# A change to a kernel

A Trainium2 kernel in raw Bass. Each change is traced through the code before it is run; then its result is given, and at the end why.

## The inputs

From the reference program:

~~~python
D_MODEL = 1024
BATCH = 1
SEQ = 256
DEPTH = 2
GRID_W = 64
CTX_LEN = 256
EPS = 1e-6
POOL_WIDTH = 512
POOL_WINDOWS = (2, 4, 8, 16)
POOL_GROUP = POOL_WIDTH // len(POOL_WINDOWS)
HY_WIDTH = 512
HY_EMB = 33
HY_BANDS = (HY_EMB - 1) // 2
HY_FILTER_HIDDEN = 64
MLA_HEADS = 8
QK_NOPE = 64
QK_ROPE = 32
QK_DIM = QK_NOPE + QK_ROPE
V_HEAD = 64
Q_LORA = 384
KV_LORA = 256
MLA_SCALE = QK_DIM ** -0.5
ROPE_BASE = 10000.0
Q_BLOCK = 128
D_FF = 4 * D_MODEL
N_BRANCH = 3
N_MOD = 6
OFF_POOL = 0
OFF_HY = OFF_POOL + POOL_WIDTH
OFF_Q = OFF_HY + 3 * HY_WIDTH
OFF_KV = OFF_Q + Q_LORA
OFF_GATE = OFF_KV + KV_LORA + QK_ROPE
D_IN = OFF_GATE + N_BRANCH * D_MODEL
kernel_name = 'hybrid_pool_hyena_mla_prefix_dit'
~~~

The reference program's inputs, by name, type and shape:

~~~text
x: float32 [1, 256, 1024]
c: float32 [1, 1024]
ctx: float32 [1, 256, 1024]
c_ctx: float32 [1024]
w_mod: float32 [2, 1024, 6144]
b_mod: float32 [2, 6144]
norm1_g: float32 [2, 1024]
norm2_g: float32 [2, 1024]
w_in: float32 [2, 1024, 5792]
pool_w: float32 [2, 4, 128, 128]
pool_scale: float32 [2, 512]
pool_out: float32 [2, 512, 1024]
hy_conv_w: float32 [2, 3, 1536]
hy_conv_b: float32 [2, 1536]
hy_f_w1: float32 [2, 33, 64]
hy_f_b1: float32 [2, 64]
hy_f_freq1: float32 [2, 64]
hy_f_w2: float32 [2, 64, 64]
hy_f_b2: float32 [2, 64]
hy_f_freq2: float32 [2, 64]
hy_f_w3: float32 [2, 64, 1024]
hy_decay: float32 [2, 2, 512]
hy_bias: float32 [2, 512]
hy_out: float32 [2, 512, 1024]
q_norm_g: float32 [2, 384]
w_uq: float32 [2, 384, 768]
kv_norm_g: float32 [2, 256]
w_ukv: float32 [2, 256, 1024]
w_o: float32 [2, 512, 1024]
w_out: float32 [2, 1024, 1024]
w_ff1: float32 [2, 1024, 4096]
w_ff2: float32 [2, 4096, 1024]
final_g: float32 [1024]
~~~

## The kernel

This version passes the check below. Parts that the changes do not touch are left out, as marked.

~~~python
import numpy as np
import concourse.bass as bass
from concourse import mybir
from contextlib import ExitStack
D = 1024
KB = D // 128
GATE_PARTS = {"c0": 0, "c1": 4, "a0": 0, "a1": 2, "a2": 4, "b0": 0, "b1": 3, "b2": 6}
B_PARTS = ("b0", "b1", "b2")
SEQ = 256
CTX = 256
T = SEQ + CTX
DEPTH = 2
EPS = 1e-6
POOL_WINDOWS = (2, 4, 8, 16)
HY = 512
HYB = HY // 128
# ... lines 17 to 19 left out
NOPE = 64
ROPE = 32
QK = NOPE + ROPE
VH = 64
QL = 384
QB = QL // 128
KVL = 256
# ... lines 27 to 30 left out
OFF_HY = 512
OFF_Q = OFF_HY + 3 * HY
OFF_KV = OFF_Q + QL
OFF_GATE = OFF_KV + KVL + ROPE
VECTORS = 6
GROUPS = DEPTH * VECTORS
SLOTS = 4
AHEAD = 3
MOD_FIRST = 2 * KB
PAIR_SLOTS = 4
WAVE = 4
WAVE_BANKS = (2, 3, 0, 1)
MOD_SLOTS = 2
MOD_COLS = D // 4
PAD = 8
NFREQ = 2 * SEQ // 2
SHIFT = 48
ROOM = 64
def _phases():
    out = []
# ... lines 51 to 57 stand in the diff
            ("uq", "MMM"), ("ukv", "MM"), ("gate_c1", "MMMM"),
            ("wo", with_mods("MMmmMMmm")),
            ("pool", with_mods("MMmmMMmm")),
            ("gate_a0", with_mods("MMmm")), ("gate_a1", with_mods("MMmm")), ("pool_w", "M"),
# ... lines 62 to 70 stand in the diff
BANKS_OF = {"wo": 2, "pool_out": 2, "hy_out": 2, "ff2a": 0.5, "ff2b": 0.5, "uq": 2, "ukv": 4, "pool_w": 4}
class Phase:
    def __init__(self, layer, name, pattern, g0, act0, dve0, part0):
        self.layer, self.name = layer, name
        self.g0, self.act0, self.dve0, self.part0 = g0, act0, dve0, part0
        self.per_unit = max(1, BANKS_OF.get(name, 1))
        self.mains = pattern.count("M")
# ... lines 78 to 86 stand in the diff
        j = -1
        for kind in pattern:
            if kind == "M":
                j += 1
                order.append(("main", p.g0 + j))
# ... lines 92 to 102 stand in the diff
        if name in BY_ACT:
            act += p.results
        else:
# ... lines 106 to 111 stand in the diff
    for kind, i in order:
        if kind == "main":
# ... lines 114 to 126 stand in the diff
_COLS, _AT = {}, 0
for _name, _n in [("c", 2 * KB), ("gain", 4 * KB * 2), ("final_g", KB), ("pool_scale", DEPTH * 4),
                  ("conv_w", DEPTH * 3 * 3 * HYB), ("conv_b", DEPTH * 3 * HYB), ("hy_bias", DEPTH * HYB),
                  ("q_g", DEPTH * QB), ("kv_g", DEPTH * KVB), ("b_mod", GROUPS * KB * 2),
                  ("f_b", 2), ("f_freq", 2), ("neg_t", 2), ("not_first", 2), ("eps", 1)]:
    _COLS[_name] = (_AT, _n)
# ... lines 133 to 143 left out
def backbone(nc, x_in, units_in, pairs_in, mod_units_in, params_in, consts_in, fwd_in, inv_in, counts_in, emb_in, f_w12_in,
# ... lines 145 to 147 left out
    ctx = ExitStack()
    with ctx:
        def alloc(scope, name, shape, dt=F):
            return scope.enter_context(nc.sbuf_tensor(name, [128, *shape], dt))
        def by_layer(scope, name, blocks, shifts):
            room = alloc(scope, name, (blocks * T + ROOM,), R)
            return [room[:, at:at + blocks * T].rearrange("p (k t) -> p k t", t=T) for at in shifts]
        def sem(name):
            return ctx.enter_context(nc.semaphore(name))
        def sems(name, n=DEPTH):
            return [sem(f"{name}_{i}") for i in range(n)]
# ... lines 159 to 169 left out
        mods = alloc(ctx, "mods", (GROUPS, KB, 2))
        mod_rows = alloc(ctx, "mod_rows", (MOD_COLS,))
        mod_ring = alloc(ctx, "mod_ring", (MOD_SLOTS, 1024))
# ... lines 173 to 176 left out
        f_rl1 = alloc(ctx, "f_rl1", (DEPTH, HYB))
        f_bias = alloc(ctx, "f_bias", (DEPTH, HYB))
        def param(name, *shape):
            at, n = _COLS[name]
            v = params[:, at:at + n]
# ... lines 182 to 189 left out
        conv_w = param("conv_w", DEPTH, 3, 3 * HYB)
        conv_b = param("conv_b", DEPTH, 3 * HYB)
        hy_bias = param("hy_bias", DEPTH, HYB)
        q_g = param("q_g", DEPTH, QB)
        kv_g = param("kv_g", DEPTH, KVB)
        b_mod = param("b_mod", GROUPS, KB, 2)
# ... lines 196 to 201 left out
        KBYTE = 256
        alloc(ctx, "pad", (32,))
        with ExitStack() as s:
            lat_sq = alloc(s, "lat_sq", (QB + KVB, T))
            alloc(s, "pad_a1", (6 * KBYTE,))
# ... lines 207 to 222 left out
            f_even = [alloc(s, "f_even", (2, HY)), mod_ring[:, 0, :].rearrange("p (a b) -> p a b", b=HY)]
            f_odd = [alloc(s, "f_odd", (2, HY)), mod_ring[:, 1, :].rearrange("p (a b) -> p a b", b=HY)]
            filt0 = alloc(s, "filt0", (FILT,))
            decay = alloc(s, "decay", (2 * HY,))
        with ExitStack() as s:
            pairs_0 = alloc(s, "pairs_0", (2, KB, 256))
            alloc(s, "pad_p", (16 * KBYTE,))
            pairs_1 = alloc(s, "pairs_1", (KB, 256))
        pair_slots = [pairs_0[:, 0, :, :], pairs_0[:, 1, :, :], pairs_1[:, :, :],
                      mod_ring[:, :, :].rearrange("p a b -> p (a b)").rearrange("p (k c) -> p k c", c=256)]
        with ExitStack() as s:
            alloc(s, "pad_n", (16 * KBYTE,))
            normed = alloc(s, "normed", (KB, T))
        with ExitStack() as s:
            alloc(s, "pad_r", (40 * KBYTE,))
            q_pe = alloc(s, "q_pe", (2, T))
            k_pe = alloc(s, "k_pe", (T,))
        with ExitStack() as s:
# ... lines 241 to 251 left out
        with ExitStack() as s:
            alloc(s, "pad_c", (16 * KBYTE,))
            y = alloc(s, "y", (KB, T))
            alloc(s, "pad_d", (16 * KBYTE + 2 * ROOM,))
# ... lines 256 to 261 left out
        with ExitStack() as s:
            alloc(s, "pad_e", (32 * KBYTE,))
            z_t = alloc(s, "z_t", (T // 128, HY))
            alloc(s, "pad_f", (4 * KBYTE + 2 * ROOM,))
            spec_tmp = alloc(s, "spec_tmp", (2, HY))
            x0 = alloc(s, "x0", (HYB, T))
            z = alloc(s, "z", (HYB, T))
# ... lines 269 to 272 left out
            conv_v = sq[:, 0, :]
            mixh_of, mixl_of = ([v.rearrange("p a b -> p (a b)").rearrange("p (s c t) -> p s c t", s=2, t=SEQ) for v in at]
                                for at in (fh_of, fl_of))
            mix = sq[:, :, :].rearrange("p a b -> p (a b)").rearrange("p (c t) -> p c t", t=SEQ)
        with ExitStack() as s:
            hid_h_of = by_layer(s, "hid_h", 16, (0, SHIFT))
# ... lines 279 to 284 stand in the diff
        params_in_s, consts_in_s, h_in_s = sem("params_loaded"), sem("consts_loaded"), sems("h_loaded", 4)
        sine_in_s, f_w3_in_s, ftab_in_s = sem("sine_inputs_loaded"), sem("f_w3_loaded"), sem("ftab_loaded")
        decay_in_s = sems("decay_loaded")
        unit_loaded = sems("unit_loaded", SLOTS)
        hi_ready, lo_ready = sem("weight_hi_ready"), sem("weight_lo_ready")
        unit_done = sem("unit_multiplied")
        part_done = sem("part_multiplied")
        act_bank_free = sem("act_bank_free")
        dve_bank_free = sem("dve_bank_free")
        pair_loaded = sems("pair_loaded", PAIR_SLOTS)
        pair_done, pair_copied, pair_turned = sem("pair_multiplied"), sem("pair_rows_copied"), sem("pair_rows_turned")
        pair_added, pair_ready = sem("pair_added"), sem("pair_ready")
# ... lines 297 to 302 stand in the diff
        mod_ready = sem("mod_ready")
        silu_sig, silu_clear, silu_ready = (sem(n) for n in ("silu_sig", "silu_clear", "silu_ready"))
        h_squared, squares_added, sumsq_ready = sem("h_squared"), sem("squares_added"), sem("sumsq_ready")
        last_squared = sem("last_block_squared")
        std_ready, rstd_ready = sem("std_ready"), sem("rstd_ready")
        normed_dve, normed_pool = sem("normed_by_vector"), sem("normed_by_gpsimd")
        x_hi, x_split = sem("x_hi_ready"), sem("x_split")
        dve_step = sem("dve_step")
        pool_step = sem("pool_step")
        act_step = sem("act_step")
        f_pre, f_arg_ready, f_sin = sem("f_pre"), sem("f_arg_ready"), sem("f_sin")
        f_env, f_parts, f_abs, f_summed = (sem(n) for n in ("f_env", "f_parts", "f_abs", "f_summed"))
        f_saved = [sems("f_saved_0", 5), sems("f_saved_1", 1) * 5]
        f_taps, f_weighted, f_l1, f_l1_ready = sem("f_taps"), sem("f_weighted"), sem("f_l1"), sem("f_l1_ready")
        f_spec, f_copied = sem("f_spec"), sem("f_copied")
        lat_sq_ready = sems("lat_sq_ready")
        lat_sumsq, lat_std, lat_rstd = sems("lat_sumsq"), sems("lat_std"), sems("lat_rstd")
        kpe_rotated, kpe_ready, kpe_spread = sem("kpe_rotated"), sem("kpe_ready"), sems("kpe_spread")
# ... lines 321 to 327 stand in the diff
        pads_clear, pool_hi = sems("pads_clear"), sems("pool_hi")
        tables_loaded, conv_mid, zv_ready, z_transposed, z_copied = (sems(n) for n in ("tables_loaded", "conv_mid", "zv_ready", "z_transposed", "z_copied"))
        z_spec, z_cross, spec_ready, conv_done, hy_mixed, hy_hi, hy_ready = (sems(n) for n in ("z_spec", "z_cross", "spec_ready", "conv_done", "hy_mixed", "hy_hi", "hy_ready"))
        spec_tmp_ready = sems("spec_tmp_ready")
        relu2_ready, hid_hi, hid_ready = sem("relu2_ready"), sem("hid_hi"), sem("hid_ready")
        out_stored = sem("out_stored")
        def streams(layer):
            return [(0, slice(0, SEQ)), (1, slice(SEQ, T))] if layer == 0 else [(0, slice(0, SEQ))]
        def drained(layer, name, count=None):
# ... lines 337 to 344 stand in the diff
            engine.wait_ge(mod_ready, count - MOD_FIRST // KB)
        def unit_width(g):
            return UNIT_WIDTHS.get(g, 1024)
        def wait_result(engine, p, j, i):
            if i == p.per_unit - 1:
                engine.wait_ge(unit_done, p.g0 + j + 1)
# ... lines 351 to 365 left out
        def await_normed(engine, v, m):
            if v < 2 * DEPTH:
                engine.wait_ge(normed_dve, KB * v + m + 1)
            elif m in BY_POOL:
                engine.wait_ge(normed_pool, BY_POOL.index(m) + 1)
# ... lines 371 to 378 left out
        def _(sp):
            sp.dma_start(params[:, :], params_in).then_inc(params_in_s, 16)
            for c in range(4):
                sp.dma_start(h[:, 2 * c:2 * c + 2, :], x_in[:, 2 * c:2 * c + 2, :]).then_inc(h_in_s[c], 16)
            for kind, i in LOADS:
                if kind == "main":
                    if i >= SLOTS:
                        sp.wait_ge(lo_ready, i - SLOTS + 1)
                    n = unit_width(i)
                    sp.dma_start(raw[:, i % SLOTS, 0:n], units_in[i, :, 0:n]).then_inc(unit_loaded[i % SLOTS], 16)
                elif kind == "pair":
                    if i >= PAIR_SLOTS:
# ... lines 391 to 398 stand in the diff
                    sp.dma_start(buffer, mod_units_in[i - MOD_FIRST]).then_inc(loaded, 16)
            for m in BY_POOL[-1], KB - 2:
                await_normed(sp, 2 * DEPTH, m)
            sp.dma_start(out, h[:, :, 0:SEQ]).then_inc(out_stored, 16)
            sp.wait_ge(out_stored, 16)
        @block.gpsimd
        def _(pool):
# ... lines 406 to 474 left out
            for layer in range(DEPTH):
# ... lines 476 to 482 left out
                pool.wait_ge(o_ready[layer], HEADS // 2 * ns)
# ... lines 484 to 488 left out
                for g, w in enumerate(POOL_WINDOWS):
# ... lines 490 to 499 left out
                    at = PAD - w // 2
                    mean = sums[:, (g + 1) % 2, 0:ns, 0:SEQ]
                    chained(pool.tensor_tensor(mean, src[:, :, at:at + SEQ], counts[:, g, 0:ns, :], ALU.mult))
# ... lines 503 to 518 left out
                add_branch(layer, "hy_out")
                squares(2 * layer + 1, layer, "w_out")
                squares(2 * layer + 2, layer, "ff2b")
# ... lines 522 to 524 left out
        def _(act):
# ... lines 526 to 529 left out
                act.wait_ge(act_step, steps[0])
            def split(g):
                if g >= UNITS:
                    return
                if g >= SLOTS:
                    act.wait_ge(unit_done, g - SLOTS + 1)
                act.wait_ge(unit_loaded[g % SLOTS], 16 * (g // SLOTS + 1))
# ... lines 537 to 547 stand in the diff
                act.activation(dst, src, ACT.Copy).then_inc(signal, 1)
            def std(v):
                n = NORM_T[v]
                if v:
                    act.wait_ge(dve_bank_free, drained((v - 1) // 2, "w_out" if v % 2 else "ff2b"))
                    act.wait_ge(squares_added, added_before(v + 1))
                    act.activation(sq[:, 1, 0:n], h[:, KB - 1, 0:n], ACT.Square).then_inc(last_squared, 1)
# ... lines 555 to 577 left out
            def gates(layer, b):
                p = PHASES[layer, "gate_" + b]
                n = width(layer)
                m0 = GATE_PARTS[b]
                for j in range(p.mains):
                    split(p.g0 + j + AHEAD)
                    act.wait_ge(unit_done, p.g0 + j + 1)
                    act.activation(sig[:, m0 + j, 0:n], ps[:, (p.act0 + j) % 2, 0:n], ACT.Sigmoid).then_inc(act_bank_free, 1)
                    mod_events(p, j)
            def straight(layer, name):
                p = PHASES[layer, name]
                for j in range(p.mains):
                    split(p.g0 + j + AHEAD)
                    yield j, p
                    mod_events(p, j)
# ... lines 593 to 628 left out
            for g in range(2, WAVE):
                split(g)
            for m in range(KB):
# ... lines 632 to 637 left out
                elif m == 1:
                    filter_envelope(0)
                elif m == 4:
# ... lines 641 to 645 left out
            split(WAVE)
# ... lines 647 to 649 left out
            split(WAVE + 1)
# ... lines 651 to 653 left out
            split(WAVE + 2)
            filter_copy(0, 3)
            split(WAVE + 3)
            lat_square(0, 4, 2 + (PHASES[0, "kv"].dve0 + 1) % 2, 4, T)
            filter_copy(0, 4)
            filter_absolutes(1)
            split(2 * WAVE)
            for i in range(5):
                filter_copy(1, i)
            for layer in range(DEPTH):
                n = width(layer)
                ns = n // SEQ
                if layer:
                    i = 0
                    for name, nt in (("q", n), ("kv", T)):
                        for j, p in straight(layer, name):
                            lat_square(layer, i, 2 + (p.dve0 + j) % 2, p.g0 + j, nt)
# ... lines 671 to 698 left out
                for jb, (hd, s) in enumerate(jobs):
# ... lines 700 to 702 left out
                    if jb >= 3:
                        act.wait_ge(pv_done[layer], (jb - 1) // 2)
                    for half in range(2 if jobs[jb][1] == 0 else 1):
                        act.activation(probs_t[jb % 3][:, 2 * half:2 * half + 2, :],
                                       ps[:, 6 + half, :].rearrange("p (k q) -> p k q", q=SEQ), ACT.Copy).then_inc(pt_act[layer], 1)
                for _ in straight(layer, "wo"):
                    pass
                for j, p in straight(layer, "pool"):
                    act.wait_ge(unit_done, p.g0 + j + 1)
# ... lines 712 to 727 left out
                for j, p in straight(layer, "hy"):
                    third, i = divmod(j, HYB)
                    act.wait_ge(unit_done, p.g0 + j + 1)
# ... lines 731 to 740 left out
                for s, b in enumerate(B_PARTS):
                    gates(layer, b)
                    if s < ns:
                        for c in range(HYB):
                            hi_copy(mixh_of[layer][:, s, c, :], mix[:, c, :], hy_mixed[layer], HYB * s + c + 1, hy_hi[layer])
                def y_hi_copy(m):
                    hi_copy(xh_of[layer][:, m, 0:n], y[:, m, 0:n], y_added[layer], KB + m + 1, y_hi[layer])
                for j, p in straight(layer, "hy_out"):
# ... lines 749 to 753 left out
                for _ in straight(layer, "w_out"):
                    pass
                norm(2 * layer + 1)
                for half in "ab":
# ... lines 758 to 761 left out
                    for j, p in straight(layer, "ff1" + half):
                        act.wait_ge(unit_done, p.g0 + j + 1)
# ... lines 764 to 772 left out
        def _(dve):
# ... lines 774 to 784 left out
            def mod_events(p, j):
                for what, v in p.after[j]:
                    if what == "turn":
                        add_mod(v)
            def add_mod(v):
                dve.wait_ge(mod_turned, v + 1 - MOD_FIRST // KB)
# ... lines 791 to 793 left out
            def loop(layer, name, drain=None):
                p = PHASES[layer, name]
                for j in range(p.mains):
                    split(p.g0 + j + AHEAD)
                    if drain is not None:
                        drain(p, j)
                    mod_events(p, j)
            def straight(layer, name):
                p = PHASES[layer, name]
                first_bank = 0 if name in BY_ACT else 2
                r0 = p.act0 if name in BY_ACT else p.dve0
                for j in range(p.mains):
                    split(p.g0 + j + AHEAD)
# ... lines 807 to 809 left out
                    mod_events(p, j)
# ... lines 811 to 822 left out
            def norm(v):
                shift = VECTORS * (v // 2) + 3 * (v % 2)
                vectors_ready(dve, shift + 2)
# ... lines 826 to 868 left out
            def filter_l1(f):
                dve.wait_ge(f_l1, f + 1)
                src = ps[:, 5, 64 + HYB * f:64 + HYB * (f + 1)]
# ... lines 872 to 894 left out
            for g in range(2, WAVE):
                split(g)
            for m in range(KB):
# ... lines 898 to 904 left out
                elif m >= 2:
# ... lines 906 to 908 left out
            for layer in range(DEPTH):
# ... lines 910 to 916 left out
                if layer == 0:
                    for i in range(WAVE):
                        latent(i, WAVE_BANKS[i])
                        split(WAVE + i)
                    latent(WAVE, 2 + (PHASES[0, "kv"].dve0 + 1) % 2)
                    filter_l1(0)
                    split(2 * WAVE)
                    dve.wait_ge(unit_done, PHASES[0, "kpe"].g0 + 1)
                    dve.tensor_copy(k_pe_raw[0:ROPE, :], ps[0:ROPE, 2 + PHASES[0, "kpe"].dve0 % 2, :]).then_inc(dve_bank_free, 1)
# ... lines 926 to 998 left out
                def outputs(jb):
                    hd, s = jobs[jb]
                    if hd % 2:
                        pair = jb // 2
                        dve.wait_ge(pv_done[layer], pair + 1)
# ... lines 1004 to 1006 left out
                        dve.tensor_tensor(fl_of[layer][:, hd // 2, t], src, fh_of[layer][:, hd // 2, t].bitcast(F), ALU.subtract)\
                           .then_inc(o_ready[layer], 1)
# ... lines 1009 to 1020 left out
                def branch_out(name, b):
                    first = {"c": 0, "a": 0, "b": KB}[b]
                    for j, i, p, bank in straight(layer, name):
                        m = 2 * j + i
                        dve.wait_ge(act_bank_free, gate_drained(layer, b, m))
                        if b != "c" and first + m >= 2:
                            dve.wait_ge(y_added[layer], first + m - 1)
# ... lines 1028 to 1052 left out
                def hy_unit(third, i):
                    p = PHASES[layer, "hy"]
                    j = third * HYB + i
                    split(p.g0 + j + AHEAD)
# ... lines 1057 to 1066 left out
                    mod_events(p, j)
                for third in range(3):
                    for i in range(HYB):
# ... lines 1070 to 1073 left out
                def spectra_product(s):
                    dve.wait_ge(z_spec[layer], 4 * (s + 1))
                    if s:
                        dve.wait_ge(conv_done[layer], HYB * s)
# ... lines 1078 to 1085 left out
                def mixed(s):
                    t = slice(s * SEQ, (s + 1) * SEQ)
                    def lo(c):
                        dve.wait_ge(hy_hi[layer], HYB * s + c + 1)
                        dve.tensor_tensor(mixl_of[layer][:, s, c, :], mix[:, c, :], mixh_of[layer][:, s, c, :].bitcast(F), ALU.subtract).then_inc(hy_ready[layer], 1)
                    if s:
                        dve.wait_ge(hy_ready[layer], HYB * s)
                    for c in range(HYB):
                        dve.wait_ge(conv_done[layer], HYB * s + c // 2 * 2 + 2)
                        chained(dve.scalar_tensor_tensor(mix[:, c, :], z[:, c, t], f_bias[:, layer, c:c + 1],
                                                         ps[:, 2 + c // 2, c % 2 * SEQ:(c % 2 + 1) * SEQ], ALU.mult, ALU.add))
                        dve.scalar_tensor_tensor(mix[:, c, :], mix[:, c, :], f_rl1[:, layer, c:c + 1], x0[:, c, t],
                                                 ALU.mult, ALU.mult).then_inc(hy_mixed[layer], 1)
                        if c:
                            lo(c - 1)
                    lo(HYB - 1)
                for s, b in enumerate(B_PARTS):
# ... lines 1103 to 1107 left out
                branch_out("hy_out", "b")
                def residual(gate):
                    def drain(p, j, m):
                        bank = 2 + (p.dve0 + m) % 2
                        dve.wait_ge(unit_done, p.g0 + j + 1)
# ... lines 1113 to 1125 left out
                vectors_ready(dve, VECTORS * layer + 3)
                loop(layer, "w_out", each_unit(residual(VECTORS * layer + 2)))
                norm(2 * layer + 1)
                for half in "ab":
                    r0 = 16 * (2 * layer + (half == "b"))
                    def square(p, j, r0=r0):
                        dve.wait_ge(hid_ready, r0 + j + 1)
# ... lines 1133 to 1137 left out
                        if j == p.mains - 1:
                            hidden_lo(j)
                    def hidden_lo(i, r0=r0):
                        dve.wait_ge(hid_hi, r0 + i + 1)
                        dve.tensor_tensor(hid_l_of[layer][:, i, 0:n], relu2[:, i % 2, 0:n],
                                          hid_h_of[layer][:, i, 0:n].bitcast(F), ALU.subtract).then_inc(hid_ready, 1)
                    if layer == 0 and half == "a":
                        dve.memset(small[:, 2:3], 0.0).then_inc(hid_ready, 2)
                        dve.memset(small[:, 3:4], 0.0).then_inc(relu2_ready, 2)
                    loop(layer, "ff1" + half, square)
                    vectors_ready(dve, VECTORS * layer + 6)
# ... lines 1149 to 1154 left out
        def _(pe):
            def three(dst, w_h, w_l, m_h, m_l, first, last):
                pe.matmul(dst, w_h, m_h, start=first, stop=False)
                pe.matmul(dst, w_h, m_l, start=False, stop=False)
                return pe.matmul(dst, w_l, m_h, start=False, stop=last)
            def cols(slot, at, n=128):
                return wh[:, slot, at:at + n], wl[:, slot, at:at + n]
            def blocks(dst, slot, mh, ml, n, k0=0, count=KB, first=True, last=True, at=0, ready=None):
                for k in range(count):
                    if ready:
                        pe.wait_ge(ready[0], ready[1] + k + 1)
                    if any(mh is v for v in mixh_of):
# ... lines 1167 to 1169 left out
                    mm = three(dst, *cols(slot, at + 128 * k), *moving, first and k == 0, last and k == count - 1)
                return mm
            def mod_unit(i):
                v, k = divmod(i, KB)
                if k == 0 and v >= 4:
                    vectors_ready(pe, v - 1)
# ... lines 1176 to 1179 left out
                                   buffer[:, j * MOD_COLS:(j + 1) * MOD_COLS], start=k == 0, stop=k == KB - 1)
                mm.then_inc(mod_done, 1)
            def turn_mod(v):
                pe.wait_ge(mod_copied, v + 1 - MOD_FIRST // KB)
                for b in range(2):
                    mm = pe.matmul(ps[:, mod_bank(v), MOD_COLS + 8 * b:MOD_COLS + 8 * b + 8], mod_rows[:, b * 128:(b + 1) * 128],
# ... lines 1186 to 1195 stand in the diff
                if m >= 2:
                    pe.wait_ge(pair_added, m - 1)
                for r in range(2):
                    for j in range(4):
                        mm = pe.matmul(ps[32 * j:32 * j + 32, 4 + m % 2, 0:256], silu_wide[:, 4 * r + j, :],
                                       pair_slots[m % PAIR_SLOTS][:, 4 * r + j, :], start=r == 0, stop=r == 1)
# ... lines 1202 to 1208 left out
            def wave_step(layer, k, units, n, ready):
                pe.wait_ge(ready[0], ready[1] + k + 1)
                for g, bank in units:
# ... lines 1212 to 1216 left out
            def wave(layer, units, n, ready):
                for k in range(KB):
                    wave_step(layer, k, units, n, ready)
            def loop(layer, name, main, j0=0):
                p = PHASES[layer, name]
                for j in range(j0, p.mains):
                    pe.wait_ge(lo_ready, p.g0 + j + 1)
                    main(p, j)
                    mod_events(p, j)
            def straight(layer, name):
                p = PHASES[layer, name]
                for j in range(p.mains):
                    pe.wait_ge(lo_ready, p.g0 + j + 1)
                    yield j, p, (p.g0 + j) % SLOTS
                    mod_events(p, j)
# ... lines 1232 to 1245 left out
            def gates(layer, b):
                n = width(layer)
                def main(p, j):
                    bank = act_bank(p, j)
                    blocks(ps[:, bank, 0:n], (p.g0 + j) % SLOTS, xh_of[layer], xl_of[layer], n).then_inc(unit_done, 1)
                loop(layer, "gate_" + b, main)
# ... lines 1252 to 1260 left out
            def filter_spectrum(f, i):
                part, at = [(f_even[f], 0), (f_even[f], 128), (f_odd[f], 2 * NFREQ), (f_odd[f], NFREQ + 128),
# ... lines 1263 to 1268 left out
                for tb in range(2):
                    mm = pe.matmul(ps[:, 7 - o % 2, :], ftab0[:, tb, at:at + 128], part[:, tb, :], start=tb == 0, stop=tb == 1)
                mm.then_inc(f_spec, 1)
            def filter_l1(f):
# ... lines 1273 to 1275 left out
                for c in range(HYB):
                    mm = pe.matmul(ps[:, 5, 64 + HYB * f + c:65 + HYB * f + c], envelope[:, f, 0, c * 128:(c + 1) * 128], ones[:, 0:1],
# ... lines 1278 to 1282 left out
            def warm(count):
                for _ in range(count):
# ... lines 1285 to 1300 left out
            first = [(g, WAVE_BANKS[g]) for g in range(WAVE)]
            for m in range(KB):
                if m + 1 < KB:
                    turn_pair(m + 1)
                wave_step(0, m, first, T, (x_split, 0))
# ... lines 1306 to 1314 left out
            def first_kv():
                p = PHASES[0, "kv"]
                pe.wait_ge(lo_ready, p.g0 + 2)
                bank = dve_bank(p, 1)
                blocks(ps[:, bank, :], (p.g0 + 1) % SLOTS, xh_of[0], xl_of[0], T).then_inc(unit_done, 1)
            def key_pe(layer):
                for j, p, slot in straight(layer, "kpe"):
                    bank = dve_bank(p, j)
                    for k in range(KB):
                        mm = three(ps[0:ROPE, bank, :], *cols(slot, k * ROPE, ROPE), xh_of[layer][:, k, :], xl_of[layer][:, k, :], k == 0, k == KB - 1)
# ... lines 1325 to 1338 left out
            pe.wait_ge(f_copied, 5 * DEPTH)
            pe.wait_ge(dve_bank_free, drained(0, "kv"))
            for layer in range(DEPTH):
                n = width(layer)
                ns = n // SEQ
                if layer:
# ... lines 1345 to 1358 stand in the diff
                        mm = pe.matmul(ps[:, bank, 0:nt], ones, lat_sq[:, first + k, 0:nt], start=k == 0, stop=k == count - 1)
                    mm.then_inc(lat_sumsq[layer], 1)
                for tb in range(T // 128):
                    for k in range(KVB):
                        mm = pe.matmul(ps[:, 7, tb:tb + 1], lat_sq[:, QB + k, tb * 128:(tb + 1) * 128], ones[:, 0:1],
                                       start=k == 0, stop=k == KVB - 1)
# ... lines 1365 to 1369 left out
                for j, p, slot in straight(layer, "uq"):
                    for i in range(2):
                        bank = dve_bank(p, 2 * j + i)
                        blocks(ps[:, bank, 0:n], slot, cqh, cql, n, count=QB, at=i * QL).then_inc((part_done, unit_done)[i], 1)
# ... lines 1374 to 1379 left out
                for j, p, slot in straight(layer, "ukv"):
                    for i in range(4):
                        bank = dve_bank(p, 4 * j + i)
                        if j == 0:
                            mm = blocks(ps[:, bank, :], slot, ckh, ckl, T, count=KVB, at=i * KVL)
                        else:
                            t = slice(128 * i, 128 * i + 128)
                            for k in range(KVB):
                                w_h, w_l = cols(slot, k * 512, 512)
# ... lines 1389 to 1401 left out
                def transposes(jb):
                    keys = T if jobs[jb][1] == 0 else CTX
                    pe.wait_ge(probs_ready[layer], 2 * jb + 2)
                    if jb:
                        pe.wait_ge(pt_act[layer], copies(jb))
                    for kb in range(keys // 128):
                        for qb in range(2):
                            at = (kb % 2) * SEQ + qb * 128
                            mm = pe.transpose(ps[:, 6 + kb // 2, at:at + 128], probs[:, 2 * (jb % 2) + qb, kb * 128:(kb + 1) * 128], ident)
                    mm.then_inc(transposed[layer], 1)
                def weighted_values(pair):
# ... lines 1413 to 1415 left out
                    if pair >= 2:
                        pe.wait_ge(o_ready[layer], pair - 1)
                    pe.wait_ge(pt_act[layer], copies(jb + 1))
# ... lines 1419 to 1423 left out
                    mm.then_inc(pv_done[layer], 1)
                def copies(jb):
                    return 2 * min(jb, HEADS) + max(jb - HEADS, 0)
                pe.wait_ge(q_ready, layer + 1)
                if ns == 2:
                    pe.wait_ge(q_ctx_ready, HEADS)
# ... lines 1430 to 1436 stand in the diff
                for jb in range(len(jobs)):
                    if jb + 2 < len(jobs):
                        scores(jb + 2)
                    transposes(jb)
                    if jb >= 2 and jb % 2 == 0:
                        weighted_values(jb // 2 - 1)
                weighted_values(len(jobs) // 2 - 1)
                def branch_out(name, ready, before):
                    mh, ml = (mixh_of[layer], mixl_of[layer]) if name == "hy_out" else (fh_of[layer], fl_of[layer])
                    for j, p, slot in straight(layer, name):
                        for i in range(2):
                            bank = dve_bank(p, 2 * j + i)
                            blocks(ps[:, bank, 0:n], slot, mh, ml, n, count=4, at=512 * i,
                                   ready=None if j + i else (ready, before)).then_inc((part_done, unit_done)[i], 1)
                branch_out("wo", o_ready[layer], HEADS // 2 * (ns - 1))
                for j, p, slot in straight(layer, "pool"):
                    bank = act_bank(p, j)
                    blocks(ps[:, bank, 0:n], slot, xh_of[layer], xl_of[layer], n).then_inc(unit_done, 1)
                gates(layer, "a0")
                gates(layer, "a1")
                for j, p, slot in straight(layer, "pool_w"):
                    for g in range(4):
                        pe.wait_ge(u_split[layer], g + 1)
                        bank = dve_bank(p, g)
                        three(ps[:, bank, 0:n], *cols(slot, 128 * g), uh[:, g, 0:n], ul[:, g, 0:n], True, True)\
# ... lines 1462 to 1464 left out
                def hy_main(p, j):
                    bank = dve_bank(p, j)
                    blocks(ps[:, bank, 0:n], (p.g0 + j) % SLOTS, xh_of[layer], xl_of[layer], n).then_inc(unit_done, 1)
                loop(layer, "hy", hy_main)
                pe.wait_ge(zv_ready[layer], HYB)
                for tb in range(2 * ns):
                    if tb >= 2:
                        pe.wait_ge(z_copied[layer], tb - 1)
                    for c in range(HYB):
                        mm = pe.transpose(ps[:, 6 + tb % 2, c * 128:(c + 1) * 128], z[:, c, tb * 128:(tb + 1) * 128], ident)
# ... lines 1475 to 1481 stand in the diff
                        pe.wait_ge(spec_tmp_ready[layer], 4 * s)
                        pe.wait_ge(z_cross[layer], 4 * s)
                    for i, at in enumerate((0, 128, NFREQ, NFREQ + 128)):
                        for tb in range(2):
                            mm = pe.matmul(ps[:, 4 + i, :], ftab[:, tb, at:at + 128], z_t[:, 2 * s + tb, :],
                                           start=tb == 0, stop=tb == 1)
                        mm.then_inc(z_spec[layer], 1)
                def inverse(s):
                    pe.wait_ge(spec_ready[layer], 4 * s + 4)
                    if s:
                        pe.wait_ge(hy_mixed[layer], HYB * s)
                    for c in range(HYB):
# ... lines 1494 to 1497 left out
                for s, b in enumerate(B_PARTS):
# ... lines 1499 to 1502 left out
                        inverse(s)
                pe.wait_ge(hy_mixed[layer], HYB * ns)
                branch_out("hy_out", hy_ready[layer], HYB * (ns - 1))
                def out_main(p, j):
                    bank = dve_bank(p, j)
                    blocks(ps[:, bank, 0:n], (p.g0 + j) % SLOTS, xh_of[layer], xl_of[layer], n,
# ... lines 1509 to 1514 stand in the diff
                        blocks(ps[:, bank, 0:n], (p.g0 + j) % SLOTS, xh_of[layer], xl_of[layer], n).then_inc(unit_done, 1)
                    if half == "a":
                        p = PHASES[layer, "ff1a"]
                        wave(layer, [(p.g0 + j, act_bank(p, j)) for j in range(2)], n, (x_split, KB * (2 * layer + 1)))
                        mod_events(p, 0)
                        mod_events(p, 1)
                    loop(layer, "ff1" + half, up, 2 if half == "a" else 0)
                    def down(p, j):
                        before = 2 + 16 * (2 * layer + (half == "b")) + 8 * j
                        if j % 2 == 0:
                            bank = dve_bank(p, j // 2)
                        else:
                            bank = 2 + (p.dve0 + j // 2) % 2
                        blocks(ps[:, bank, 0:n], (p.g0 + j) % SLOTS, hid_h_of[layer], hid_l_of[layer], n, k0=8 * (j % 2),
# ... lines 1529 to 1534 stand in the diff
        v = a.reshape(k // 128, 128, m // cols, cols).transpose(2, 1, 0, 3)
        return v.reshape(m // cols, 128, k // 128 * cols)
    def padded(a):
        return np.concatenate([a, np.zeros((*a.shape[:2], 1024 - a.shape[2]), a.dtype)], axis=2) if a.shape[2] < 1024 else a
    out = []
    for (layer, name), p in PHASES.items():
        w_in = w["w_in"][layer]
        def columns(at, n):
            return split_k(w_in[:, at:at + n], 128)
# ... lines 1544 to 1546 left out
        if name == "q":
            mains = columns(OFF_Q, QL)
        elif name == "kv":
            mains = columns(OFF_KV, KVL)
        elif name == "kpe":
            mains = padded(split_k(w_in[:, OFF_KV + KVL:OFF_GATE], ROPE))
        elif name.startswith("gate_"):
            mains = columns(OFF_GATE + "abc".index(name[5]) * D, D)[GATE_PARTS[name[5:]]:]
        elif name == "uq":
# ... lines 1556 to 1558 left out
            mains = padded(v)
        elif name == "ukv":
            u = w["w_ukv"][layer].reshape(KVL, HEADS, NOPE + VH)
            k = split_k(u[:, :, :NOPE].reshape(KVL, -1), 128).transpose(1, 0, 2).reshape(1, 128, 1024)
            mains = np.concatenate([k, split_k(u[:, :, NOPE:].reshape(KVL, -1), 512)])
        elif name in ("wo", "pool_out", "hy_out"):
            mains = pairs(w[{"wo": "w_o"}.get(name, name)][layer])
        elif name == "pool":
            mains = columns(0, OFF_HY)
        elif name == "pool_w":
            mains = padded(w["pool_w"][layer].transpose(1, 0, 2).reshape(1, 128, 512))
        elif name == "hy":
            x0, x1, v = (columns(OFF_HY + i * HY, HY) for i in range(3))
            mains = np.concatenate([x1, v, x0])
        elif name == "w_out":
            mains = split_k(w["w_out"][layer], 128)
        elif name.startswith("ff1"):
            mains = split_k(w["w_ff1"][layer], 128)["ab".index(name[-1]) * 16:][:16]
        elif name.startswith("ff2"):
            rows = w["w_ff2"][layer].reshape(2, 2, 1024, D)["ab".index(name[-1])]
            v = np.stack([split_k(r, 128) for r in rows], axis=1)
            mains = v.reshape(16, 128, 1024)
        out.extend(mains[:p.mains])
    return np.stack(out)
def _mod_units(w):
    return w["w_mod"].reshape(DEPTH, KB, 128, VECTORS, D).transpose(0, 3, 1, 2, 4).reshape(-1, 128, D)[MOD_FIRST:]
def _pairs(w):
    first = w["w_mod"][0, :, :2 * D].reshape(KB, 128, 2, KB, 128)
    return first.transpose(3, 1, 0, 2, 4).reshape(KB, 128, KB, 256)
def _params(w):
# ... lines 1589 to 1609 left out
    for name, (at, n) in _COLS.items():
        out[:, at:at + n] = cols[name]
    return out
def _tables():
# ... lines 1614 to 1633 left out
    turn = 2 * np.pi * (t * k % n) / n
    c, s = np.cos(turn), -np.sin(turn)
    nyquist = (-1.0) ** np.arange(SEQ)
    s_ny = s.copy()
    s_ny[:, 0] = nyquist
    c_ny = c[:, :128].copy()
# ... lines 1640 to 1645 left out
    at = np.arange(SEQ)
    per = [np.minimum(at + w // 2, SEQ) - np.maximum(at - w // 2, 0) for w in POOL_WINDOWS]
# ... lines 1648 to 1654 left out
def kernel(**inputs):
# ... lines 1656 to 1665 left out
    arrays = {
        "x": tokens.T.reshape(KB, 128, T).transpose(1, 0, 2),
        "units": _units(w),
# ... lines 1669 to 1678 left out
    args = [nc.dram_tensor(k, v.shape, mybir.dt.float32, kind="ExternalInput").ap() for k, v in arrays.items()]
    scratch = nc.dram_tensor("filters", (DEPTH, 128, FILT), mybir.dt.float32, kind="Internal").ap()
    out = nc.dram_tensor("out", (128, KB, SEQ), mybir.dt.float32, kind="ExternalOutput").ap()
# ... lines 1682 to 1684 left out
~~~

## The check

Each version is built for the chip and then run in the instruction-level simulator with its race detector on. The run must end, and the outputs must be finite and agree with the reference within bounds. A version can fail by a data race, a semaphore race, a deadlock, NaN or inf, wrong values, a read of memory that it has not written, or a refusal by the build. The simulator fills memory that was never written with NaN and refuses most reads of bytes that still belong to an earlier tile. The race detector takes semaphore waits and drains, with what follows from them, as order. Queue order serves between TensorE's matmuls and transposes, except in the row-tile case below; on another engine it does not order a compute instruction's write after an earlier compute instruction's read, whatever the distance. It also counts as data races, when nothing orders them, two engines on one PSUM bank and 32-partition quadrant, reads included; two matmuls from different row tiles of one tiling mode into one bank and quadrant; and two Pool instructions in which different Q7 cores both read or both write the same 16 partitions, the cores being counted from each operand's start partition. A wait on an engine's compute instruction covers its earlier compute instructions. Most reads of SBUF or PSUM bytes last written under another tensor's name are refused, padding included.

## Change 1, to the kernel above

~~~diff
--- before.py
+++ after.py
@@ -51,7 +51,7 @@
     for layer in range(DEPTH):
         first = layer == 0
         def with_mods(pattern):
-            return pattern if first else pattern.replace("m", "")
+            return pattern if first else pattern.replace("m", "").replace("t", "")
         out += [(layer, *p) for p in [
             ("q", "MMM"), ("kv", "MM"), ("kpe", "M"),
             ("gate_c0", "MMMM"),
@@ -62,9 +62,9 @@
             ("gate_a2", with_mods("MMmmMMmm")), ("pool_out", "MMMM"),
             ("hy", with_mods("MMmmMMmmMMmmMMmmMMMM")), ("gate_b0", "MMM"), ("gate_b1", "MMM"), ("gate_b2", "MM"),
             ("hy_out", "MMMM"),
-            ("w_out", with_mods("MMmmMMmmMMmmMMmm")),
-            ("ff1a", with_mods("MMmmMMmmMMMmmMMMmmMMMmmMMMmm")), ("ff2a", with_mods("MMmmMMmmMMMmmMMMmmMMMmmMMMmm")),
-            ("ff1b", with_mods("MMmmMMmmMMMmmMMMmmMMMmmMMMmm")), ("ff2b", with_mods("MMmmMMmmMMMmmMMMmmMMMmmMMMmm")),
+            ("w_out", "MMMMMMMM" + ("mmmm" + 7 * "t" if first else "mmm" + 5 * "t")),
+            ("ff1a", with_mods("MMMMMMmmMMMmmMMMmmMMmmMM")), ("ff2a", with_mods("MMMMmmMMMmmMMMmmMMmmMMmmMM")),
+            ("ff1b", with_mods("MMMMmmMMMmmMMMmmMMmmMMmmMM")), ("ff2b", with_mods("MM" * 8 + "mmmm" + 5 * "t")),
         ]]
     return out
 BY_ACT = (*("gate_" + b for b in GATE_PARTS), "pool", "ff1a", "ff1b")
@@ -78,9 +78,10 @@
         self.parts = (self.per_unit - 1) * self.mains
         self.results = int(self.mains * BANKS_OF.get(name, 1))
         self.after = [[] for _ in range(self.mains)]
+        self.tail = []
 def plan():
     out, g, act, dve, part = {}, 0, 0, 0, 0
-    mod, turn, order = MOD_FIRST, None, []
+    mod, copy, copied, turn, order = MOD_FIRST, None, False, None, []
     for layer, name, pattern in _phases():
         p = Phase(layer, name, pattern, g, act, dve, part)
         out[layer, name] = p
@@ -92,11 +93,21 @@
                 if turn is not None:
                     p.after[j].append(("turn", turn))
                     turn = None
+                if copy is not None:
+                    if copied:
+                        turn, copy, copied = copy, None, False
+                    else:
+                        p.after[j].append(("copy", copy))
+                        copied = True
             else:
-                p.after[j].append(("unit", mod))
+                (p.tail if kind == "t" else p.after[j]).append(("unit", mod))
                 order.append(("unit", mod))
                 if mod % KB == KB - 1:
-                    turn = mod // KB
+                    if kind == "t":
+                        copy = mod // KB
+                    else:
+                        p.after[j].append(("copy", mod // KB))
+                        turn = mod // KB
                 mod += 1
         g += p.mains
         part += p.parts
@@ -106,6 +117,10 @@
             dve += p.results
     assert mod == KB * GROUPS and turn is None
     return out, g, order
+def gap_units(layer, name, count):
+    p = PHASES[layer, name]
+    units = [i for what, i in p.after[-1] + p.tail if what == "unit"]
+    return units[-count:]
 def load_order(order):
     at = {what: place for place, what in enumerate(order)}
     keys = []
@@ -114,13 +129,23 @@
             before = i - SLOTS - AHEAD
             key = at["main", before] + 0.25 if before >= 0 else -1.0 + i / 1000
         else:
-            key = at["unit", i - MOD_SLOTS] if i >= MOD_FIRST + MOD_SLOTS else at["main", 4 * WAVE]
+            if i in GAP_SLOTS:
+                layer, name, slot = GAP_SLOTS[i]
+                key = at["main", PHASES[layer, GAP_FREE[name]].g0 + slot] + 0.3
+            else:
+                r = RING.index(i)
+                key = at["unit", RING[r - MOD_SLOTS]] if r >= MOD_SLOTS else at["main", 4 * WAVE]
         keys.append((key, len(keys), kind, i))
     loads = [(kind, i) for _, _, kind, i in sorted(keys)]
     first = [("pair", 0), ("main", 0), ("main", 1), ("pair", 1), ("main", 2), ("main", 3), ("pair", 2), ("pair", 3),
              ("pair", 4), ("pair", 5), ("main", 4), ("pair", 6), ("pair", 7), ("main", 5)]
     return first + [load for load in loads if load not in first]
 PHASES, UNITS, ORDER = plan()
+GAP_FREE = {"w_out": "hy_out", "ff2b": "ff2b"}
+GAP_SLOTS = {i: (layer, name, slot) for layer, name, count in ((0, "w_out", 9), (0, "ff2b", 7), (1, "w_out", 8))
+             for slot, i in enumerate(gap_units(layer, name, count))}
+GAP_COUNTS = {(0, "w_out"): 9, (0, "ff2b"): 16, (1, "w_out"): 24}
+RING = [i for kind, i in ORDER if kind == "unit" and i not in GAP_SLOTS]
 UNIT_WIDTHS = {PHASES[layer, name].g0 + j: n for layer in range(DEPTH) for name, n in (("kpe", KB * ROPE), ("uq", 2 * QL), ("pool_w", 512))
                for j in range(PHASES[layer, name].mains)}
 LOADS = load_order(ORDER)
@@ -279,6 +304,12 @@
             hid_l_of = by_layer(s, "hid_l", 16, (0, SHIFT))
             relu = alloc(s, "relu", (2, T))
             relu2 = alloc(s, "relu2", (2, T))
+        with ExitStack() as s:
+            alloc(s, "pad_g", (48 * KBYTE + 2 * ROOM,))
+            gap_w_out = alloc(s, "gap_w_out", (9, 1024))
+        with ExitStack() as s:
+            alloc(s, "pad_h", (64 * KBYTE + 2 * ROOM,))
+            gap_ff2b = alloc(s, "gap_ff2b", (7, 1024))
         S_BANKS = (4, 5, 2, 3)
         neg_max, row_sum = small[:, 8:12], small[:, 12:16]
         ps = ctx.enter_context(nc.psum_tensor("ps", [128, 8, 512], F))
@@ -297,6 +328,7 @@
         x_squared, x_full = sem("x_squared"), sem("x_full_ready")
         x_paired_pool, x_paired_dve = sem("x_paired_by_gpsimd"), sem("x_paired_by_vector")
         mod_loaded = sems("mod_unit_loaded", MOD_SLOTS)
+        gap_loaded = sem("gap_units_loaded")
         mod_done = sem("mod_unit_multiplied")
         mod_copied = sem("mod_rows_copied")
         mod_turned = sem("mod_rows_turned")
@@ -321,7 +353,7 @@
         q_ctx_ready = sem("q_ctx_ready")
         qpe_rotated, q_ready = sem("qpe_rotated"), sem("q_ready")
         scores_ready, max_ready, exp_done, probs_ready = (sems(n) for n in ("scores_ready", "max_ready", "exp_done", "probs_ready"))
-        transposed, pt_act, pt_dve, pv_done, o_ready = (sems(n) for n in ("transposed", "pt_act", "pt_dve", "pv_done", "o_ready"))
+        transposed, pt_act, pv_done, o_ready = (sems(n) for n in ("transposed", "pt_act", "pv_done", "o_ready"))
         y_added = sems("y_added")
         y_hi, y_split = sems("y_hi"), sems("y_split")
         counts_loaded, pool_mean, u_hi, u_split = (sems(n) for n in ("counts_loaded", "pool_mean", "u_hi", "u_split"))
@@ -337,8 +369,11 @@
             p = PHASES[layer, name]
             return 2 + (p.act0 if name in BY_ACT else p.dve0) + (p.results if count is None else count)
         def mod_slot(i):
-            slot = (i - MOD_FIRST) % MOD_SLOTS
-            return mod_ring[:, slot, :], mod_loaded[slot], 16 * ((i - MOD_FIRST) // MOD_SLOTS + 1)
+            if i in GAP_SLOTS:
+                layer, name, slot = GAP_SLOTS[i]
+                return {"w_out": gap_w_out, "ff2b": gap_ff2b}[name][:, slot, :], gap_loaded, 16 * GAP_COUNTS[layer, name]
+            r = RING.index(i)
+            return mod_ring[:, r % MOD_SLOTS, :], mod_loaded[r % MOD_SLOTS], 16 * (r // MOD_SLOTS + 1)
         def mod_bank(v):
             return 4 + v % 2
         def vectors_ready(engine, count):
@@ -391,8 +426,14 @@
                         sp.wait_ge(pair_done, i - PAIR_SLOTS + 1)
                     sp.dma_start(pair_slots[i % PAIR_SLOTS], pairs_in[i]).then_inc(pair_loaded[i % PAIR_SLOTS], 16)
                 else:
-                    if i >= MOD_FIRST + MOD_SLOTS:
-                        sp.wait_ge(mod_done, i - MOD_FIRST - MOD_SLOTS + 1)
+                    if i in GAP_SLOTS:
+                        layer, name, slot = GAP_SLOTS[i]
+                        if slot == 0 and name == "w_out":
+                            sp.wait_ge(hy_mixed[layer], HYB * (DEPTH - layer))
+                        elif slot == 0:
+                            sp.wait_ge(hid_ready, 2 + 16 * (2 * layer + 2))
+                    elif RING.index(i) >= MOD_SLOTS:
+                        sp.wait_ge(mod_done, RING[RING.index(i) - MOD_SLOTS] - MOD_FIRST + 1)
                     else:
                         sp.wait_ge(f_spec, 5 * DEPTH)
                     buffer, loaded, _ = mod_slot(i)
@@ -537,11 +578,13 @@
                 n = unit_width(g)
                 act.activation(wh[:, g % SLOTS, 0:n], raw[:, g % SLOTS, 0:n], ACT.Copy).then_inc(hi_ready, 1)
             def mod_events(p, j):
-                for what, i in p.after[j]:
-                    if what == "unit" and i % KB == KB - 1:
-                        copy_mod(i // KB)
+                for what, v in p.after[j]:
+                    if what == "copy":
+                        copy_mod(v)
             def copy_mod(v):
                 act.wait_ge(mod_done, KB * (v + 1) - MOD_FIRST)
+                if v > MOD_FIRST // KB:
+                    act.wait_ge(mod_turned, v - MOD_FIRST // KB)
                 act.activation(mod_rows[:, :], ps[:, mod_bank(v), 0:MOD_COLS], ACT.Copy).then_inc(mod_copied, 1)
             def hi_copy(dst, src, wait, value, signal):
                 act.wait_ge(wait, value)
@@ -1186,10 +1229,10 @@
                                    pick, start=True, stop=True)
                 mm.then_inc(mod_turned, 1)
             def mod_events(p, j):
-                for what, i in p.after[j]:
+                for what, i in p.after[j] if j < p.mains else p.tail:
                     if what == "turn":
                         turn_mod(i)
-                    else:
+                    elif what == "unit":
                         mod_unit(i)
             def pair(m):
                 pe.wait_ge(pair_loaded[m % PAIR_SLOTS], 16 * (m // PAIR_SLOTS + 1))
@@ -1345,14 +1388,16 @@
                     p = PHASES[layer, "q"]
                     wave(layer, [(p.g0 + j, dve_bank(p, j)) for j in range(2)], n, (x_split, 2 * KB * layer))
                     mod_events(p, 0)
+                    mod_events(p, 1)
                     pe.wait_ge(lo_ready, p.g0 + 3)
                     bank = dve_bank(p, 2)
                     blocks(ps[:, bank, 0:n], (p.g0 + 2) % SLOTS, xh_of[layer], xl_of[layer], n).then_inc(unit_done, 1)
+                    mod_events(p, 2)
                     for j, p, slot in straight(layer, "kv"):
                         bank = dve_bank(p, j)
                         blocks(ps[:, bank, :], slot, xh_of[layer], xl_of[layer], T).then_inc(unit_done, 1)
                     key_pe(layer)
-                    vectors_ready(pe, GROUPS)
+                    vectors_ready(pe, GROUPS - 1)
                 for first, count, bank, nt in ((0, QB, 4, n), (QB, KVB, 5, T)):
                     pe.wait_ge(lat_sq_ready[layer], first + count)
                     for k in range(count):
@@ -1430,7 +1475,7 @@
                 pe.wait_ge(kpe_spread[layer], HEADS)
                 pe.wait_ge(act_bank_free, drained(layer, "gate_c1"))
                 if layer:
-                    vectors_ready(pe, GROUPS)
+                    vectors_ready(pe, GROUPS - 1)
                 pe.wait_ge(dve_bank_free, drained(layer, "ukv"))
                 scores(0)
                 scores(1)
@@ -1475,7 +1520,7 @@
                     mm.then_inc(z_transposed[layer], 1)
                 pe.wait_ge(z_copied[layer], 2 * ns)
                 pe.wait_ge(tables_loaded[layer], 48)
-                vectors_ready(pe, GROUPS if layer else MOD_FIRST // KB + 3)
+                vectors_ready(pe, GROUPS - 1 if layer else MOD_FIRST // KB + 3)
                 pe.wait_ge(dve_bank_free, drained(layer, "hy"))
                 def transform(s):
                     if s:
@@ -1509,6 +1554,7 @@
                            ready=None if j else (y_split[layer], 0)).then_inc(unit_done, 1)
                 loop(layer, "w_out", out_main)
                 rms(2 * layer + 1)
+                mod_events(PHASES[layer, "w_out"], KB)
                 for half in "ab":
                     def up(p, j):
                         bank = act_bank(p, j)
@@ -1529,6 +1575,8 @@
                                first=j % 2 == 0, last=j % 2 == 1, ready=(hid_ready, before) if j < 2 else None).then_inc(unit_done, 1)
                     loop(layer, "ff2" + half, down)
                 rms(2 * layer + 2)
+                if layer == 0:
+                    mod_events(PHASES[layer, "ff2b"], 2 * KB)
 def _units(w):
     def split_k(a, cols):
         k, m = a.shape
~~~

### Trace

1. Hunks in order.
- `_phases`: strips "t" in layer 1; moves mod units in w_out, ff1a, ff2a, ff1b, ff2b; layer 1 w_out gets units.
- `Phase`/`plan`: a `tail` list and explicit "copy" events.
- `gap_units`, `GAP_SLOTS`, `GAP_COUNTS`, `RING`, `load_order`: some units leave the two-slot ring.
- Allocation: `gap_w_out` (9x4 KiB) and `gap_ff2b` (7x4 KiB), overlaid.
- Semaphores: `gap_loaded` added, `pt_dve` removed.
- `mod_slot` and SP: buffers, waits on `hy_mixed`, `hid_ready`, `mod_done`.
- ACT: `copy_mod` driven by "copy", with a `mod_turned` wait.
- PE: tails after `rms`, q events 1 and 2, `GROUPS - 1` in three waits.

2. Do the units total 80 (96 - 16)? Layer 0: wo 4, pool 4, a0 2, a1 2, a2 4, hy 8 make 24; w_out 11, ff1a 8, ff2a 10, ff1b 10, ff2b 9 make 72; layer 1 w_out 8 makes 80. The M counts stay 8 and 16. Ranges: w_out 40..50, ff1a 51..58, ff2a 59..68, ff1b 69..78, ff2b 79..87, layer 1 w_out 88..95. `assert mod == KB * GROUPS` holds.

3. Copy and turn placement. Unit 47 is "t", so copy 5 lands in ff1a after[0], `turn` is set at j=1, and turn 5 lands in after[2]. Unit 79 is "m": copy 9 in ff2b after[15], turn 9 in layer 1 q after[0]. Unit 87 is "t": copy 10 in q after[0], turn 10 in q after[2]. Unit 95: copy 11 in layer 1 ff1a after[0], turn 11 in after[2]. The PE now runs `mod_events(p, 1)` and `mod_events(p, 2)` for q; in ff1a it runs 0 and 1 and then loops from 2. No event is lost on the PE. ACT's q `straight` runs every j. The DVE's layer 1 q lines are left out; the printed DVE `loop` runs `mod_events` for every j.

4. Can `act.wait_ge(mod_turned, v - 2)` stall? Copy 10 needs 8 turns (vectors 2..9). Turn 9 runs on the PE in q after[0] and needs `mod_copied` 8, that is copy 9, done by ACT in ff2b j=15 if the left-out ff2 loop runs its events. Copy 9 needs `mod_done` 64, unit 79, which precedes it in the PE's own order. ACT reaches copy 10 after the wave, and nothing in turn 9 needs it. Copy 5 needs unit 47 (`mod_done` 32), in the w_out tail before the ff1a wave. Copy 11 needs 9 turns, through vector 10. No cycle. The wait also orders the `mod_rows` rewrite after the PE's read.

5. Banks, `4 + v % 2`. `if k == 0 and v >= 4: vectors_ready(pe, v - 1)` guards reuse. Unit 48 (v=6) needs vector 4 added: turned in hy after[8]. Unit 56 at ff1a j=11 needs vector 5: j=2. Unit 64 at ff2a j=9 needs 6: turned at ff1a j=12. Unit 72 at ff1b j=6 needs 7: ff2a j=10. Unit 80 needs 8: ff1b j=7. Unit 88 needs 9: layer 1 q. Tail 48..50 writes bank 4 while copy 5 reads bank 5. Distinct.

6. Layer 1 banks 4 and 5 also serve the latent sums. `vectors_ready(pe, GROUPS - 1)` waits for vectors through 10, the last touching them there. Vector 11 starts in w_out, after `inverse` waited `spec_ready`, so the spectra in banks 4..7 have been consumed as far as the printed chain shows. The bank of `rms` is left out; partial vectors straddle it now as pending ones did.

7. Are vectors ready for consumers? norm(1) waits 5 (v4, hy). Layer 0 ff2a waits 6: v5 is added in the ff1a loop just before. norm(2) waits 8: v7, ff2a. Layer 1 w_out waits 9: v8, ff1b. norm(3) waits 11: v10, q. Layer 1 ff2a waits 12: v11 in ff1a. All precede.

8. Gap semaphore. Layer 0 w_out has units 42..50 in slots 0..8 with value 144; ff2b has 81..87 with 256; layer 1 has 88..95 with 384. The DMA page says intermediate counts tell nothing, so could a later group fill an earlier wait? The second group issues after `hid_ready` 34, reached only after ff1b results, which follow the PE's w_out tail. The third needs `hy_mixed[1]`, behind the ff2b tail on the PE. Each wait is a full total.

9. Ring: 40, 41, then 51..80. Unit 51 waits `mod_done` 25 (unit 40), unit 52 waits 26. `mod_done` rises in unit order, tails included, so a slot is rewritten after its read. Can SP stick? Gap slot 0 of w_out follows main load hy_out.g0+7, which needs `lo_ready` hy_out.g0+4; that split is made at hy_out j=0, after mixing. Thus `hy_mixed` 8 (4 in layer 1) is already due and needs nothing SP still holds. For ff2b, load ff2b.g0+7 needs the split at ff2b j=0, after `hid_ready` 34. Unit 51's load sits after ff1a loads up to index 6, so the PE can reach unit 40. Slots 1 and up inherit slot 0's wait by SP order.

10. Memory. `gap_w_out` starts at 48 KiB + 512 B and ends at 84.5 KiB. x0 begins at 32+8+4.5+4 = 48.5 KiB and z follows to 64.5. Both are last read by the DVE ops that signal `hy_mixed`, and 8 or 4 covers every stream. What lies from 64.5 up is partly in left-out lines; inverse operands there are finished, since mixing waits `conv_done`. Are the mix parts, read during hy_out, inside? fh_of and fl_of are allocated in left-out lines; y's `pad_d` of 16 KiB + 2 ROOM after 32 KiB fits two four-block rooms ending at 48.5, an inference rather than proof.

11. Later writers. hid_l and relu (64.5 to 68.5) overlap `gap_w_out`, but are written from ff1a results, after the tail in PE order; the tensor engine page says matmuls complete in program order. `gap_ff2b` at 64.5 to 92.5 overlays relu and relu2. `hid_ready` 34 follows the last lo subtraction, which itself follows the hi copy, so relu2 is free; relu was read before. hid_l ends at 64.5 and stays readable. Layer 1 norm writes normed (16 to 32 KiB) during the tail: disjoint. Other layer 1 region writers that are printed follow PE results or `o_ready[1]`. Pool's lines before that wait are left out.

12. Legality: the buffers are fp32 [128, 1024] slices in SBUF, as the ring's, and are read under the name the DMA wrote. `pt_dve` has no printed use; the printed waits use `pt_act`. The region's former top is left out, so no space total can be formed.

13. Weighing: event order, counts, banks and SP order close. The riskiest access is the DMA into `gap_w_out` during hy_out, closed by `sp.wait_ge(hy_mixed[layer], HYB * (DEPTH - layer))` for x0 and z. What remains is unseen allocation above 64.5 KiB and unseen early layer 1 writers during the ff2b tail; a race there would be the likeliest failure. The forecast is a pass.

Verdict before the run: it passes the check (chance of passing: 73 in 100).

### Result

The version passed the check. It also gave the right result on a Trainium2 chip.

## Why change 1 passed

A near version deadlocked:

~~~text
DeadlockException: Deadlock detected!
simulate(): machine quiescent with 43 timeline(s) still parked — deadlock:
  core 0 I-2305: parked on SemWait { wait: SyncWait { sync_type: semaphore, id: 117, ant_name: Some("unit_multiplied"), wait_mode: sem_ge_imm, wait_value: Some(141), wait_reg: None }, receive_overhead_ns: 8 }
  core 0 I-4372: parked on SemWait { wait: SyncWait { sync_type: semaphore, id: 139, ant_name: Some("mod_rows_turned"), wait_mode: sem_ge_imm, wait_value: Some(9), wait_reg: None }, receive_overhead_ns: 7 }
[cut]
~~~

From that version to this one:

~~~diff
--- before.py
+++ after.py
@@ -82,5 +82,5 @@
 def plan():
     out, g, act, dve, part = {}, 0, 0, 0, 0
-    mod, copy, turn, order = MOD_FIRST, None, None, []
+    mod, copy, copied, turn, order = MOD_FIRST, None, False, None, []
     for layer, name, pattern in _phases():
         p = Phase(layer, name, pattern, g, act, dve, part)
@@ -95,6 +95,9 @@
                     turn = None
                 if copy is not None:
-                    p.after[j].append(("copy", copy))
-                    turn, copy = copy, None
+                    if copied:
+                        turn, copy, copied = copy, None, False
+                    else:
+                        p.after[j].append(("copy", copy))
+                        copied = True
             else:
                 (p.tail if kind == "t" else p.after[j]).append(("unit", mod))
@@ -1386,7 +1389,9 @@
                     wave(layer, [(p.g0 + j, dve_bank(p, j)) for j in range(2)], n, (x_split, 2 * KB * layer))
                     mod_events(p, 0)
+                    mod_events(p, 1)
                     pe.wait_ge(lo_ready, p.g0 + 3)
                     bank = dve_bank(p, 2)
                     blocks(ps[:, bank, 0:n], (p.g0 + 2) % SLOTS, xh_of[layer], xl_of[layer], n).then_inc(unit_done, 1)
+                    mod_events(p, 2)
                     for j, p, slot in straight(layer, "kv"):
                         bank = dve_bank(p, j)
~~~

The easiest place to break is layer 1's "q" phase. There the PE runs its events by hand, not through a `loop`, so an event in `p.after[j]` happens only if `mod_events(p, j)` is written out.

Unit 87 is a "t" unit, so copy 10 goes into "q" `after[0]`, next to turn 9. In the near version, `turn, copy = copy, None` ran at that same main of "q", which put turn 10 in `after[1]`. Its PE ran only `mod_events(p, 0)`, so turn 10 was never issued. Turns 2 to 9 bring `mod_turned` to 8. The message shows a wait for "mod_rows_turned" 9. That is likely the DVE's `add_mod(10)`, since `v + 1 - MOD_FIRST // KB` is 9; the engine is not printed.

By the printed patterns, layer 1's "kv" starts at unit 139. The wait for "unit_multiplied" 141 is therefore for its second unit, behind the same stop.

Now turn 10 stands in `after[2]`, and `mod_events(p, 2)` issues it. `mod_events(p, 1)` finds an empty list on the PE. The near plan with only `mod_events(p, 1)` added was not run.

The rule comes from the code: each planned event needs a call on the engine that serves it. The original kernel's "q" pattern had no events past the turn in `after[0]`, so one call sufficed.

The trace in hindsight. Step 3 decided it: it put copy 10 in "q" `after[0]` and turn 10 in `after[2]`, and noted that the PE now runs both added calls. Step 4 correctly found that copy 11 needs nine turns, which layer 1 can reach only if turn 10 runs.

Step 9 is false in "Ring: 40, 41, then 51..80": `RING` holds 16 to 41 and then 51 to 80, 56 units. The waits it derived, 25 and 26, are right. Step 10 is slightly off in "Both are last read by the DVE ops that signal `hy_mixed`": that op reads `x0`, while `z` is read by the chained op just before it, which a wait on `hy_mixed` also covers.

Steps 10 and 11 rested partly on left-out allocations and on Pool lines that are not printed, and step 4 on the left-out ff2 loop. The pass settles these doubts for the simulator, with no race or foreign read found.

To carry over. When a schedule table moves events to other indices, check for each engine that serves them that every index is visited, above all where a phase is unrolled by hand and calls `mod_events` for chosen indices only.
